# A change to a kernel

A Trainium2 kernel in Tile for eight cores. Each change is traced through the code before it is run; then its result is given, and at the end why.

## The inputs

From the reference program:

~~~python
D_MODEL = 1024
BATCH = 1
SEQ = 512
DEPTH = 1
N_ATTN_HEADS = 8
HEAD_DIM = 64
ATTN_WIDTH = N_ATTN_HEADS * HEAD_DIM
MOBA_BLOCK = 256
MOBA_TOPK = 3
MOBA_Q_BLOCK = 64
N_SGU_GROUPS = 8
SGU_GROUP_DIM = 64
SGU_WIDTH = N_SGU_GROUPS * SGU_GROUP_DIM
SGU_CHUNK = 128
D_FF = 2816
CONV_WIDTH = 3
N_MOD = 6
EPS = 1e-6
IN_WIDTH = 3 * ATTN_WIDTH + 2 * SGU_WIDTH + 2 * D_MODEL
kernel_name = 'hybrid_moba_gmlp_convffn_adaln'
_drawn_inputs = setup_float32
def setup_float32(seed: int = 0) -> dict:
    key = jax.random.key(0)
    ks = jax.random.split(key, 18)
    def nrm(k, shape, scale):
        return jax.random.normal(k, shape, jnp.float32) * scale
    L = DEPTH
    return {
        'x': nrm(ks[0], (BATCH, SEQ, D_MODEL), 1.0),
        'c': nrm(ks[1], (BATCH, D_MODEL), 1.0),
        'w_mod': nrm(ks[2], (L, D_MODEL, N_MOD * D_MODEL), 0.5 * D_MODEL ** -0.5),
        'b_mod': nrm(ks[3], (L, N_MOD * D_MODEL), 0.02),
        'g_mix': 1.0 + nrm(ks[4], (L, D_MODEL), 0.05),
        'w_in': nrm(ks[5], (L, D_MODEL, IN_WIDTH), D_MODEL ** -0.5),
        'g_sgu': 1.0 + nrm(ks[6], (L, SGU_WIDTH), 0.05),
        'w_sgu_s': nrm(ks[7], (L, N_SGU_GROUPS, SGU_CHUNK, SGU_CHUNK), SGU_CHUNK ** -0.5),
        'b_sgu_s': 1.0 + nrm(ks[8], (L, N_SGU_GROUPS, SGU_CHUNK), 0.1),
        'w_attn_br': nrm(ks[9], (L, ATTN_WIDTH, D_MODEL), ATTN_WIDTH ** -0.5),
        'w_sgu_br': nrm(ks[10], (L, SGU_WIDTH, D_MODEL), SGU_WIDTH ** -0.5),
        'w_out': nrm(ks[11], (L, D_MODEL, D_MODEL), D_MODEL ** -0.5),
        'g_ffn': 1.0 + nrm(ks[12], (L, D_MODEL), 0.05),
        'w_up': nrm(ks[13], (L, D_MODEL, 2 * D_FF), D_MODEL ** -0.5),
        'w_conv': nrm(ks[14], (L, CONV_WIDTH, 2 * D_FF), CONV_WIDTH ** -0.5),
        'b_conv': nrm(ks[15], (L, 2 * D_FF), 0.02),
        'w_down': nrm(ks[16], (L, D_FF, D_MODEL), D_FF ** -0.5),
        'g_final': 1.0 + nrm(ks[17], (D_MODEL,), 0.05),
    }
def setup_float32(seed=0):
    import zlib
    import numpy as np
    out = dict(_drawn_inputs(seed))
    spreads = {}
    factors = {'b_mod': 2.904,
     'g_mix': 6.102,
     'g_sgu': 8.0,
     'b_sgu_s': 5.113,
     'g_ffn': 4.069,
     'b_conv': 8.0}
    for name, (base, spread) in spreads.items():
        noise = np.random.default_rng([zlib.crc32(name.encode()), seed]).standard_normal(out[name].shape)
        drawn = base * np.exp(spread * noise) if base else spread * noise
        out[name] = jnp.asarray(drawn.astype(out[name].dtype))
    for name, factor in factors.items():
        out[name] = (out[name] * factor).astype(out[name].dtype)
    return out
def setup_inputs():
    return {k: jnp.asarray(v).astype(jnp.bfloat16) for k, v in setup_float32(0).items()}
~~~

## The kernel

This version passes the check below.

~~~python
import concourse.bass as bass
from concourse.libnrt import PhysicalAddress, get_dma_mask_from_physical, logical_to_physical_core_id
from concourse import mybir
BF = mybir.dt.bfloat16
F32 = mybir.dt.float32
ACT = mybir.ActivationFunctionType
ALU = mybir.AluOpType
AX = mybir.AxisListType
SEQ8 = ("core_a", "core_b", "hbm")
EPS = 1e-6
NEG = -1e30
SYNC = mybir.DependencyInfo(mybir.DependencyClass.Sync, mybir.DependencyReason.DATA)
BLK = [(0, 128), (128, 128), (256, 96)]
def input_shard_spec():
    return {
        "x": (None, SEQ8, None),
        "c": (None, SEQ8),
        "w_mod": (None, SEQ8, None),
        "w_down": (None, SEQ8, None),
        "w_attn_br": (None, None, SEQ8),
        "w_sgu_br": (None, None, SEQ8),
        "w_out": (None, SEQ8, None),
        "g_sgu": (None, SEQ8),
        "w_sgu_s": (None, SEQ8, None, None),
        "b_sgu_s": (None, SEQ8, None),
    }
def kernel(tc, ins, outs):
    nc = tc.nc
    V, S, G, T, P = nc.vector, nc.scalar, nc.gpsimd, nc.tensor, nc.sync
    x, c, w_mod, b_mod, g_mix = ins["x"], ins["c"], ins["w_mod"], ins["b_mod"], ins["g_mix"]
    w_in, g_sgu, w_sgu, b_sgu = ins["w_in"], ins["g_sgu"], ins["w_sgu_s"], ins["b_sgu_s"]
    w_ab, w_sb, w_out, g_ffn = ins["w_attn_br"], ins["w_sgu_br"], ins["w_out"], ins["g_ffn"]
    w_up, w_conv, b_conv, w_down, g_fin = ins["w_up"], ins["w_conv"], ins["b_conv"], ins["w_down"], ins["g_final"]
    out = outs[0]
    from contextlib import ExitStack
    es = ExitStack()
    cp = es.enter_context(tc.sbuf_pool(name="cp", bufs=1))
    psp = es.enter_context(tc.psum_pool(name="psp", bufs=1))
    def sb(shape, dt, name):
        return cp.tile(shape, dt, name=name)
    bank = [0]
    order8 = (5, 6, 2, 4, 3, 0, 1, 7)
    def ps(dt=F32, b=None):
        if b is None:
            b = order8[bank[0] % 8]; bank[0] += 1
        return psp.tile([128, 512 if dt == F32 else 1024], dt, name=f"ps{b}", tag=f"b{b}")
    E = mybir.EngineType
    es.enter_context(tc.manual_schedule(engines={E.PE, E.Activation, E.DVE, E.SP, E.Pool}))
    def gate(load, inst):
        tc.add_manual_dep(load.ins, inst.ins.name, SYNC, reason="keep the DMA queues free for the exchange")
        return load
    c_sb = sb([128, 1], BF, "c_sb")
    x_sb = sb([64, 1024], BF, "x_sb")
    wmod = sb([128, 6144], BF, "wmod")
    vec_sb = sb([48, 128], BF, "vec_sb")
    gmx_sb = sb([8, 128], BF, "gmx_sb")
    gff_sb = sb([8, 128], BF, "gff_sb")
    win = sb([128, 8, 576], BF, "win")
    P.dma_start(out=x_sb[:], in_=x[0, :, :])
    S.dma_start(out=c_sb[:], in_=c[0, :].rearrange("(p o) -> p o", o=1))
    S.preload_act_table(ACT.Abs_reciprocal_sqrt)
    P.dma_start(out=wmod[:, 0:2048], in_=w_mod[0, :, 0:2048])
    S.dma_start(out=vec_sb[:], in_=b_mod[0, :].rearrange("(j p) -> j p", p=128))
    pid = nc.sync.partition_id()
    def load_win(dst, col, n):
        return P.dma_start(out=win[:, :, dst:dst + n],
                           in_=w_in[0, :, bass.ds(pid * n + col, n)].rearrange("(c p) n -> p c n", p=128))
    load_win(0, 0, 64)
    load_win(64, 512, 64)
    P.dma_start(out=gmx_sb[:], in_=g_mix[0, :].rearrange("(j p) -> j p", p=128))
    idf = sb([128, 128], F32, "idf")
    idb = sb([128, 128], BF, "idb")
    ones = sb([128, 128], BF, "ones")
    zer = sb([128, 512], BF, "zer")
    mskN = sb([128, 128], BF, "mskN")
    mskT = sb([128, 128], BF, "mskT")
    tri = sb([128, 128], BF, "tri")
    mhalf = sb([128, 4], F32, "mhalf")
    epsT = sb([128, 1], F32, "epsT")
    qT = sb([128, 512], BF, "qT"); kT = sb([128, 512], BF, "kT")
    vaug = sb([128, 4, 65], BF, "vaug")
    m16 = sb([128, 16], F32, "m16")
    esel = sb([128, 2, 32], BF, "esel")
    pair = sb([128, 128], F32, "pair")
    G.memset(idf[:], 0.0)
    G.affine_select(out=idf[:], in_=idf[:], compare_op=ALU.not_equal, fill=1.0, base=0, pattern=[[-1, 128]], channel_multiplier=1)
    V.memset(zer[:], 0.0)
    V.memset(ones[:], 1.0)
    V.memset(mhalf[:], -0.5)
    V.memset(epsT[:], EPS)
    G.memset(mskN[:], 0.0)
    G.affine_select(out=mskN[:], in_=mskN[:], compare_op=ALU.is_ge, fill=NEG, base=0, pattern=[[-1, 128]], channel_multiplier=1)
    G.memset(mskT[:], 0.0)
    G.affine_select(out=mskT[:], in_=mskT[:], compare_op=ALU.is_ge, fill=NEG, base=0, pattern=[[1, 128]], channel_multiplier=-1)
    G.memset(tri[:], 1.0)
    G.affine_select(out=tri[:], in_=tri[:], compare_op=ALU.is_ge, fill=0.0, base=0, pattern=[[1, 128]], channel_multiplier=-1)
    def warm(n):
        pwm = ps()
        for _ in range(n):
            T.matmul(pwm[:], lhsT=zer[:, 0:128], rhs=zer[:], start=True, stop=True, skip_group_check=True)
    modA_s = sb([128, 16], F32, "modA_s"); modA_d = sb([128, 8, 16], F32, "modA_d")
    modM_s = sb([128, 24], F32, "modM_s"); modM_d = sb([128, 8, 24], F32, "modM_d")
    modG_s = sb([1, 1024], BF, "modG_s"); modG_d = sb([8, 1024], BF, "modG_d")
    xn_s = [sb([128, 256], BF, f"xn_s{i}") for i in range(2)]
    xn_d = [sb([128, 8, 256], BF, f"xn_d{i}") for i in range(2)]
    ss_s = sb([128, 4], F32, "ss_s"); ss_d = sb([128, 8, 4], F32, "ss_d")
    gt_s = sb([128, 2, 512], BF, "gt_s")
    at_s = [sb([128, 256], BF, f"at_s{i}") for i in range(2)]
    at_d = [sb([128, 8, 256], BF, f"at_d{i}") for i in range(2)]
    z_s = [sb([128, 1024], BF, f"z_s{i}") for i in range(4)]
    z_d = [sb([128, 1024], BF, f"z_d{i}") for i in range(4)]
    h2_s = [sb([128, 256], BF, f"h2_s{i}") for i in range(2)]
    h2_d = [sb([128, 8, 256], BF, f"h2_d{i}") for i in range(2)]
    y_s = [sb([128, 1024], BF, f"y_s{i}") for i in range(4)]
    y_d = [sb([128, 1024], BF, f"y_d{i}") for i in range(4)]
    o_s = [sb([128, 256], BF, f"o_s{i}") for i in range(2)]
    o_d = [sb([128, 8, 256], BF, f"o_d{i}") for i in range(2)]
    for t in o_d:
        V.memset(t[:], 0.0)
    cc = es.enter_context(tc.collective(
        replica_groups=[list(range(8))], sems=23,
        shared_outs=[t[:] for t in (modA_d, modM_d, modG_d, *xn_d, ss_d, *at_d, *z_d, *h2_d, *y_d, *o_d)]))
    nsem = [0]
    def gather(d, s, pat="R p f -> S p R f"):
        sem = cc.sems[nsem[0]]; nsem[0] += 1
        inc = cc.remote_dma_broadcast_einops(d, s, remote_sem=sem, repeat=pat)
        cc.wait_inc(sem, inc, acquire=[d])
    def a2a(d, s, pat="R p (S s) -> S p R s"):
        sem = cc.sems[nsem[0]]; nsem[0] += 1
        inc = cc.remote_dma_broadcast_einops(d, s, remote_sem=sem, rearrange=pat)
        cc.wait_inc(sem, inc, acquire=[d])
    sqx = sb([64, 1024], BF, "sqx"); ssx = sb([64, 2], F32, "ssx"); rsx = sb([64, 1], F32, "rsx")
    tnh = sb([128, 1], F32, "tnh"); chalf = sb([128, 1], F32, "chalf"); cact = sb([128, 1], BF, "cact")
    warm(9)
    V.tensor_scalar(chalf[:], c_sb[:], 0.5, None, ALU.mult)
    V.scalar_tensor_tensor(sqx[:, 512:1024], x_sb[:, 512:1024], 1.0 / 1024, x_sb[:, 512:1024], ALU.mult, ALU.mult, accum_out=ssx[:, 1:2])
    S.activation(sqx[:, 0:512], x_sb[:, 0:512], ACT.Square, scale=1.0 / 32, accum_out=ssx[:, 0:1])
    ssq = sb([64, 1], F32, "ssq")
    V.tensor_tensor(ssq[:], ssx[:, 0:1], ssx[:, 1:2], ALU.add)
    V.tensor_copy(idb[:], idf[:])
    S.activation(rsx[:], ssq[:], ACT.Abs_reciprocal_sqrt, bias=epsT[0:64])
    S.preload_act_table(ACT.Gelu_apprx_tanh)
    S.activation(tnh[:], c_sb[:], ACT.Tanh, scale=0.5)
    xn = sb([64, 1024], BF, "xn")
    def mod_mm(j0, n, pm=None):
        pm = pm or ps()
        for j in range(n):
            T.matmul(pm[:, j:j + 1], lhsT=wmod[:, (j0 + j) * 128:(j0 + j + 1) * 128], rhs=cact[:],
                     start=(j == 0), stop=True, skip_group_check=True)
        return pm
    vec = sb([128, 56], F32, "vec")
    b8 = sb([128, 48], F32, "b8")
    vt = ps(BF)
    T.transpose(vt[:, 0:48], vec_sb[:], idb[0:48, 0:48])
    pt = [ps(BF) for _ in range(2)]
    for h in range(2):
        V.tensor_scalar(xn[:, 512 * h:512 * h + 512], x_sb[:, 512 * h:512 * h + 512], rsx[:], None, ALU.mult)
        for k in range(4):
            kk = 4 * h + k
            T.transpose(pt[h][:, k * 64:k * 64 + 64], xn[:, kk * 128:kk * 128 + 128], idb[0:64, 0:64])
    warm(2)
    V.tensor_copy(xn_s[0][:], pt[0][:, 0:256])
    last_xn = V.tensor_copy(xn_s[1][:], pt[1][:, 0:256])
    V.scalar_tensor_tensor(cact[:], tnh[:], 1.0, chalf[:], ALU.add, ALU.mult)
    V.tensor_copy(vec[:, 0:48], vt[:, 0:48])
    V.tensor_scalar(b8[:], vec[:, 0:48], 0.125, None, ALU.mult)
    pmA = mod_mm(0, 16)
    last_modA = V.tensor_tensor(modA_s[:], pmA[:, 0:16], b8[:, 0:16], ALU.add)
    gather(xn_d[0][:], xn_s[0][:])
    gather(modA_d[:], modA_s[:])
    gather(xn_d[1][:], xn_s[1][:])
    mA = sb([128, 16], F32, "mA")
    mMF = sb([128, 24], F32, "mMF")
    mM = mMF[:, 0:8]; mF = mMF[:, 8:24]
    wbr = sb([128, 8, 128], BF, "wbr")
    wo = sb([128, 1024], BF, "wo")
    cv = sb([8, 352], BF, "cv")
    gate(load_win(128, 2048, 64), last_modA)
    load_win(192, 1536, 64)
    load_win(256, 1024, 64)
    load_win(320, 2560, 128)
    load_win(448, 3584, 128)
    wsg = sb([128, 128], BF, "wsg")
    bsg = sb([128, 1], BF, "bsg")
    gsg = sb([128, 64], BF, "gsg")
    P.dma_start(out=wsg[:], in_=w_sgu[0, 0, :, :])
    P.dma_start(out=bsg[:], in_=b_sgu[0, 0, :].rearrange("(p o) -> p o", o=1))
    P.dma_start(out=gsg[:], in_=g_sgu[0:1, :].broadcast_to([128, 64]))
    P.dma_start(out=gff_sb[:], in_=g_ffn[0, :].rearrange("(j p) -> j p", p=128))
    load_mod = lambda j0, n: P.dma_start(out=wmod[:, 128 * j0:128 * (j0 + n)], in_=w_mod[0, :, 128 * j0:128 * (j0 + n)])
    def load_wbr(i, w):
        return P.dma_start(out=wbr[64 * i:64 * i + 64], in_=w[0, :, :].rearrange("(r p) n -> p r n", p=64))
    load_wbr(0, w_ab)
    load_mod = lambda j0, n: P.dma_start(out=wmod[:, 128 * j0:128 * (j0 + n)], in_=w_mod[0, :, 128 * j0:128 * (j0 + n)])
    bgf = sb([1, 1024], BF, "bgf")
    eighth = sb([1, 1], BF, "eighth")
    pt2 = ps(BF)
    for k in range(8):
        T.transpose(pt2[:, k * 64:k * 64 + 64], x_sb[:, k * 128:k * 128 + 128], idb[0:64, 0:64])
    pg1 = ps(BF)
    T.transpose(pg1[:, 0:8], gmx_sb[:], idb[0:8, 0:8])
    V.tensor_copy(vec[:, 48:56], pg1[:, 0:8])
    xT = sb([128, 8, 64], F32, "xT")
    S.activation(xT[:].rearrange("p a b -> p (a b)"), pt2[:, 0:512], ACT.Copy)
    V.memset(qT[64:128, :], 0.0)
    V.memset(kT[64:128, :], 0.0)
    V.memset(vaug[:], 1.0)
    V.tensor_reduce(mA[:], modA_d[:].rearrange("p r f -> p f r"), AX.X, ALU.add)
    A1 = sb([128, 8], F32, "A1")
    V.scalar_tensor_tensor(A1[:], mA[:, 8:16], 1.0, vec[:, 48:56], ALU.add, ALU.mult)
    hT = sb([128, 8, 512], BF, "hT")
    for k in range(8):
        xnv = xn_d[k // 4][:].rearrange("p r (c s) -> p c r s", c=4)[:, k % 4]
        hk = hT[:, k].rearrange("p (r s) -> p r s", r=8)
        if k in (2, 5):
            S.activation(hk, xnv, ACT.Identity, scale=A1[:, k:k + 1], bias=mA[:, k:k + 1])
        else:
            V.tensor_scalar(hk, xnv, A1[:, k:k + 1], mA[:, k:k + 1], ALU.mult, ALU.add)
    warm(7)
    pq = ps(b=0); pk = ps(b=1)
    for i, k in enumerate((0, 1, 2, 3, 4, 6, 5, 7)):
        T.matmul(pq[0:64, :], lhsT=win[:, k, 0:64], rhs=hT[:, k], start=(i == 0), stop=(i == 7))
        T.matmul(pk[64:128, :], lhsT=win[:, k, 64:128], rhs=hT[:, k], start=(i == 0), stop=(i == 7))
    S.activation(qT[0:64, :], pq[0:64, :], ACT.Copy, scale=0.125)
    V.tensor_copy(kT[0:64, :], pk[64:128, :])
    def nat(p, t, w, c0, n, st):
        for k in range(8):
            T.matmul(p[:, w:w + n], lhsT=hT[:, k, t * 128:t * 128 + 128], rhs=win[:, k, c0:c0 + n],
                     start=(k == 0 and st), stop=(k == 7), skip_group_check=True)
    gvu = sb([128, 4, 128], F32, "gvu")
    sqv = sb([128, 4, 64], F32, "sqv")
    negm = sb([128, 4], F32, "negm")
    dg = sb([128, 512], BF, "dg")
    wsgT = sb([128, 128], BF, "wsgT")
    gff = sb([128, 8], F32, "gff")
    cvT = sb([128, 3, 8], F32, "cvT")
    PT = [sb([128, 384], BF, "PT0"), sb([128, 4, 256], BF, "PT1")]
    ssr = sb([128, 4], F32, "ssr"); rsv = sb([128, 4], F32, "rsv")
    vsn = sb([128, 4, 64], BF, "vsn")
    comb = sb([128, 4, 128], BF, "comb")
    rec = sb([128, 4, 1], F32, "rec")
    def score(i, b):
        p = ps(b=b)
        n = (i + 1) * 128
        T.matmul(p[:, 0:n], lhsT=qT[:, i * 128:n], rhs=kT[:, 0:n], start=True, stop=False, skip_group_check=True)
        T.matmul(p[:, i * 128:n], lhsT=idb[:], rhs=mskN[:], start=False, stop=True, skip_group_check=True)
        return p
    def row_max(i, p):
        V.tensor_reduce(negm[:, i:i + 1], p[:, 0:(i + 1) * 128], AX.X, ALU.max, negate=True)
    def diag(i):
        V.tensor_scalar(dg[:, i * 128:i * 128 + 128], idb[:], negm[:, i:i + 1], None, ALU.mult)
    def square(t):
        return V.scalar_tensor_tensor(sqv[:, t], gvu[:, t, 0:64], 1.0, gvu[:, t, 0:64], ALU.mult, ALU.mult, accum_out=ss_s[:, t:t + 1])
    def score_T(p, o, kt, c0, first):
        c0 = max(c0, kt * 128)
        n = (256 if c0 < 256 else 512) - c0
        T.matmul(p[:, o:o + n], lhsT=kT[:, kt * 128:kt * 128 + 128], rhs=qT[:, c0:c0 + n], start=first, stop=False, skip_group_check=True)
        T.matmul(p[:, o:o + n], lhsT=ones[:], rhs=dg[:, c0:c0 + n], start=False, stop=kt * 128 < c0, skip_group_check=True)
        if c0 == kt * 128:
            T.matmul(p[:, o:o + 128], lhsT=idb[:], rhs=mskT[:], start=False, stop=True, skip_group_check=True)
    pv = [ps(b=2), ps(b=5)]
    pS = {}
    for u in range(2):
        for t in range(2):
            nat(pv[u], 2 * u + t, t * 128, 128, 128, t == 0)
        for i, b in (((1, 3), (0, 4)), ((3, 6), (2, 7)))[u]:
            pS[i] = score(i, b)
    for u in range(2):
        S.activation(gvu[:, 2 * u:2 * u + 2], pv[u][:, 0:256].rearrange("p (t n) -> p t n", t=2), ACT.Gelu_apprx_tanh)
    S.preload_act_table(ACT.Exp)
    row_max(1, pS[1]); row_max(0, pS[0])
    diag(1); diag(0)
    for t in range(4):
        last_ss = square(t)
    gather(ss_d[:], ss_s[:])
    gate(load_wbr(1, w_sb), last_ss)
    load_mod(16, 24)
    row_max(3, pS[3]); row_max(2, pS[2])
    diag(3); diag(2)
    pT0 = ps(b=3)
    score_T(pT0, 0, 0, 0, True)
    score_T(pT0, 256, 1, 0, False)
    S.activation(PT[0][:], pT0[:, 0:384], ACT.Exp)
    pvv = ps(b=0)
    for t in range(4):
        nat(pvv, t, t * 64, 256, 64, t == 0)
    V.tensor_reduce(ssr[:], ss_d[:].rearrange("p r f -> p f r"), AX.X, ALU.add)
    V.tensor_scalar(ssr[:], ssr[:], 1.0 / 512, EPS, ALU.mult, ALU.add)
    G.tensor_tensor(rsv[:], ssr[:], mhalf[:], ALU.pow)
    V.tensor_copy(vaug[:, :, 0:64], pvv[:, 0:256].rearrange("p (t n) -> p t n", t=4))
    pg = [ps(b=2), ps(b=4)]
    def gate_mm(g, ks):
        for k in ks:
            T.matmul(pg[g][:], lhsT=win[:, k, 320 + 128 * g:448 + 128 * g], rhs=hT[:, k], start=(k == 0), stop=(k == 7))
    gate_mm(0, range(0, 2))
    pT1 = [ps(b=5), ps(b=6)]
    for kt in range(4):
        score_T(pT1[kt // 2], 256 * (kt % 2), kt, 256, kt % 2 == 0)
    S.activation(PT[1][:, 0:2].rearrange("p a b -> p (a b)"), pT1[0][:], ACT.Exp)
    S.activation(PT[1][:, 2:4].rearrange("p a b -> p (a b)")[:, 0:384], pT1[1][:, 0:384], ACT.Exp)
    pw = ps(BF, b=1)
    T.transpose(pw[:, 0:128], wsg[:], idb[:])
    T.transpose(pw[:, 128:136], gff_sb[:], idb[0:8, 0:8])
    V.tensor_tensor(wsgT[:], pw[:, 0:128], tri[:], ALU.mult)
    V.tensor_copy(gff[:], pw[:, 128:136])
    def keysT(i, kt):
        if i < 2:
            o = 256 * kt + 128 * (i - kt)
            return PT[0][:, o:o + 128]
        o = 128 * (i - max(kt, 2))
        return PT[1][:, kt, o:o + 128]
    po = [ps(b=7), ps(b=1)]
    pmx = [ps(b=3), ps(b=5)]
    psg = [ps(BF, b=0), ps(BF, b=6)]
    pov = [p[:, 0:130].rearrange("p (t n) -> p t n", t=2) for p in po]
    ts = [slice(0, 2), slice(2, 4)]
    def values(u):
        for j in range(2):
            i = 2 * u + j
            for kt in range(i + 1):
                T.matmul(po[u][:, j * 65:j * 65 + 65], lhsT=keysT(i, kt), rhs=vaug[:, kt],
                         start=(j == 0 and kt == 0), stop=(kt == i), skip_group_check=True)
    def head(u):
        V.reciprocal(rec[:, ts[u]], pov[u][:, :, 64:65])
        V.tensor_tensor(comb[:, ts[u], 0:64], pov[u][:, :, 0:64], rec[:, ts[u]].broadcast_to([128, 2, 64]), ALU.mult)
    def sgu_norm(u):
        for t in range(2 * u, 2 * u + 2):
            V.scalar_tensor_tensor(vsn[:, t], gvu[:, t, 0:64], rsv[:, t:t + 1], gsg[:], ALU.mult, ALU.mult)
    def sgu_mix(u):
        T.matmul(pmx[u][:, 0:128], lhsT=wsgT[:], rhs=vsn[:, ts[u]].rearrange("p t n -> p (t n)"), start=True, stop=True)
    def sgu_out(u):
        V.scalar_tensor_tensor(comb[:, ts[u], 64:128], pmx[u][:, 0:128].rearrange("p (t n) -> p t n", t=2), bsg[:], gvu[:, ts[u], 64:128], ALU.add, ALU.mult)
    def flip(u):
        for j in range(2):
            T.transpose(psg[u][:, j * 128:j * 128 + 128], comb[:, 2 * u + j], idb[:])
    values(0); head(0)
    gate_mm(0, range(2, 5))
    sgu_norm(0); sgu_mix(0); sgu_norm(1); sgu_out(0)
    values(1); head(1)
    gate_mm(0, range(5, 6))
    flip(0)
    S.activation(at_s[0][:], psg[0][:, 0:256], ACT.Copy, scale=0.5)
    gather(at_d[0][:], at_s[0][:])
    gate_mm(0, range(6, 7))
    sgu_mix(1); sgu_out(1)
    gate_mm(0, range(7, 8))
    flip(1)
    last_at = S.activation(at_s[1][:], psg[1][:, 0:256], ACT.Copy, scale=0.5)
    gather(at_d[1][:], at_s[1][:])
    S.activation(gt_s[:, 0], pg[0][:], ACT.Tanh, scale=0.5)
    gate_mm(1, range(0, 3))
    gate_mm(1, range(3, 8))
    S.activation(gt_s[:, 1], pg[1][:], ACT.Tanh, scale=0.5)
    S.preload_act_table(ACT.Abs_reciprocal_sqrt)
    pmM = mod_mm(16, 24, ps(b=5))
    V.tensor_tensor(modM_s[:], pmM[:, 0:24], b8[:, 16:40], ALU.add)
    gather(modM_d[:], modM_s[:])
    V.memset(esel[:], 0.0)
    V.memset(eighth[:], 0.125)
    V.tensor_reduce(m16[:], idb[:].rearrange("p (r i) -> p i r", i=16), AX.X, ALU.add)
    V.tensor_reduce(pair[:, 0:32], idf[:].rearrange("p (r i) -> p i r", i=32), AX.X, ALU.add)
    for u in range(2):
        V.tensor_copy(esel[:, u, 16 * u:16 * u + 16], m16[:])
    for u in range(1, 4):
        V.tensor_copy(pair[:, 32 * u:32 * u + 32], pair[:, 0:32])
    wup = sb([128, 8, 704], BF, "wup")
    wdn = sb([128, 3, 1024], BF, "wdn")
    gfb = sb([128, 256], BF, "gfb")
    def load_wup(kh, h):
        return P.dma_start(out=wup[:, 4 * kh:4 * kh + 4, 352 * h:352 * h + 352],
                           in_=w_up[0, 512 * kh:512 * kh + 512, bass.ds(pid * 352 + 2816 * h, 352)].rearrange("(c p) n -> p c n", p=128))
    gate(P.dma_start(out=wo[:], in_=w_out[0, :, :]), last_at)
    load_mod(40, 8)
    P.dma_start(out=bgf[:], in_=b_mod[0:1, 5120:6144])
    for h in range(2):
        P.dma_start(out=cv[4 * h:4 * h + 3, :], in_=w_conv[0, :, bass.ds(pid * 352 + 2816 * h, 352)])
        P.dma_start(out=cv[4 * h + 3:4 * h + 4, :], in_=b_conv[0:1, bass.ds(pid * 352 + 2816 * h, 352)])
    load_wup(0, 0)
    load_wup(0, 1)
    load_wup(1, 0)
    mT = sb([128, 512], BF, "mT")
    A2 = sb([128, 8], F32, "A2")
    m1 = [sb([128, 256], BF, f"m1{u}") for u in range(2)]
    m2 = [sb([128, 256], BF, f"m2{u}") for u in range(2)]
    for u in range(2):
        pa = ps(b=(3, 1)[u]); pb = ps(b=(0, 7)[u])
        for r in range(8):
            T.matmul(pa[:, 0:256], lhsT=wbr[0:64, r], rhs=at_d[u][0:64, r], start=(r == 0), stop=(r == 7))
            T.matmul(pb[:, 0:256], lhsT=wbr[64:128, r], rhs=at_d[u][64:128, r], start=(r == 0), stop=(r == 7))
        cs = slice(256 * u, 256 * u + 256)
        V.scalar_tensor_tensor(m1[u][:], gt_s[:, 0, cs], 1.0, pa[:, 0:256], ALU.add, ALU.mult)
        V.scalar_tensor_tensor(m2[u][:], gt_s[:, 1, cs], 1.0, pb[:, 0:256], ALU.add, ALU.mult)
        rows = lambda a: a[:].rearrange("p (r t i) -> p r t i", t=4, i=16)
        V.tensor_tensor(mT[:].rearrange("p (t r i) -> p r t i", t=4, i=16)[:, 4 * u:4 * u + 4], rows(m1[u]), rows(m2[u]), ALU.add)
    V.tensor_reduce(mMF[:], modM_d[:].rearrange("p r f -> p f r"), AX.X, ALU.add)
    V.scalar_tensor_tensor(A2[:], mF[:, 8:16], 1.0, gff[:], ALU.add, ALU.mult)
    for t in range(4):
        for h in range(2):
            pz = ps()
            T.matmul(pz[:], lhsT=mT[:, 128 * t:128 * t + 128], rhs=wo[:, 512 * h:512 * h + 512], start=True, stop=True)
            dst = z_s[t][:, 512 * h:512 * h + 512]
            if h:
                last_z = V.tensor_copy(dst, pz[:])
            else:
                S.activation(dst, pz[:], ACT.Copy)
        a2a(z_d[t][:], z_s[t][:], "R (S i) f -> S (R i) f")
    gate(load_wup(1, 1), last_z)
    P.dma_start(out=wdn[:, 0], in_=w_down[0, 0:128, :])
    pgr = [ps() for _ in range(2)]
    for h in range(2):
        T.matmul(pgr[h][0:1, :], lhsT=cact[:], rhs=wmod[:, 5120 + 512 * h:5632 + 512 * h], start=True, stop=False)
        T.matmul(pgr[h][0:1, :], lhsT=eighth[:], rhs=bgf[:, 512 * h:512 * h + 512], start=False, stop=True)
        S.activation(modG_s[:, 512 * h:512 * h + 512], pgr[h][0:1, :], ACT.Copy)
    gather(modG_d[:], modG_s[:], "R p f -> S (R p) f")
    x2 = sb([128, 8, 64], F32, "x2")
    xg = sb([128, 2, 8, 32], F32, "xg")
    sq2 = sb([128, 2, 8, 32], BF, "sq2")
    x2A = sb([128, 2, 8, 32], F32, "x2A")
    h2t = sb([128, 2, 8, 32], F32, "h2t")
    rs2 = sb([128, 2, 32], F32, "rs2")
    pc = ps(BF)
    for b, (o, n) in enumerate(BLK):
        T.transpose(pc[0:n, b * 8:b * 8 + 8], cv[:, o:o + n], idb[0:8, 0:8])
    S.activation(cvT[:, 0:2].rearrange("p b f -> p (b f)"), pc[:, 0:16], ACT.Copy)
    S.activation(cvT[0:96, 2], pc[0:96, 16:24], ACT.Copy)
    cols = lambda v: v.unsqueeze(2).broadcast_to([128, 8, 32])
    sl2 = [slice(0, 32), slice(32, 64)]
    def sums(a):
        pw2 = ps()
        for t in range(2):
            for cb in range(8):
                T.matmul(pw2[:, cb * 32 + 16 * t:cb * 32 + 16 * t + 16], lhsT=z_d[2 * a + t][:, cb * 128:cb * 128 + 128],
                         rhs=esel[:, 0, 0:16], start=(t == 0 and cb == 0), stop=(t == 1), skip_group_check=True)
        V.tensor_tensor(xg[:, a], pw2[:, 0:256].rearrange("p (c s) -> p c s", c=8), cols(mM), ALU.mult)
        V.tensor_tensor(x2[:, :, sl2[a]], xg[:, a], xT[:, :, sl2[a]], ALU.add)
        S.activation(sq2[:, a], x2[:, :, sl2[a]], ACT.Square)
    def scaled(a):
        V.tensor_tensor(x2A[:, a], x2[:, :, sl2[a]], cols(A2), ALU.mult)
    def sumsq(a):
        pss = ps()
        for b in range(8):
            T.matmul(pss[:, 0:32], lhsT=ones[:], rhs=sq2[:, a, b], start=(b == 0), stop=(b == 7))
        S.activation(rs2[:, a], pss[:, 0:32], ACT.Abs_reciprocal_sqrt, scale=1.0 / 1024, bias=epsT[:])
    def normed(a):
        V.tensor_tensor(h2t[:, a], x2A[:, a], rs2[:, a].unsqueeze(1).broadcast_to([128, 8, 32]), ALU.mult)
        inst = V.tensor_tensor(h2_s[a][:].rearrange("p (c s) -> p c s", c=8), h2t[:, a], cols(mF[:, 0:8]), ALU.add)
        gather(h2_d[a][:], h2_s[a][:])
        return inst
    sums(0); scaled(0)
    warm(2)
    sums(1)
    sumsq(0)
    normed(0)
    warm(2)
    scaled(1); sumsq(1)
    last_h2 = normed(1)
    S.preload_act_table(ACT.Silu)
    gbc = sb([128, 1024], BF, "gbc")
    wdg = sb([128, 3, 1024], BF, "wdg")
    pgb = [ps() for _ in range(2)]
    for h in range(2):
        T.matmul(pgb[h][:], lhsT=ones[0:8, :], rhs=modG_d[:, 512 * h:512 * h + 512], start=True, stop=True)
        S.activation(gbc[:, 512 * h:512 * h + 512], pgb[h][:], ACT.Copy)
    warm(5)
    gate(P.dma_start(out=wdn[:, 1], in_=w_down[0, 128:256, :]), last_h2)
    P.dma_start(out=wdn[0:96, 2], in_=w_down[0, 256:352, :])
    for q in range(4):
        P.dma_start(out=gfb[32 * q:32 * q + 32, :], in_=g_fin[256 * q:256 * q + 256].rearrange("(o n) -> o n", o=1).broadcast_to([32, 256]))
    def fold_gate(b):
        n = BLK[b][1]
        V.tensor_tensor(wdg[0:n, b], wdn[0:n, b], gbc[0:n], ALU.mult)
    hv = [h[:].rearrange("p r (c s) -> p c r s", c=8) for h in h2_d]
    ff = [sb([128, 512], BF, f"ff{b}") for b in range(3)]
    ta = [[sb([128, 512], F32, f"t{b}{g}") for g in range(2)] for b in range(2)]
    sl = [sb([128, 512], F32, f"sl{b}") for b in range(2)]
    def up(pu, b, g, a):
        o, n = BLK[b]
        w = lambda k: wup[:, k, 352 * g + o:352 * g + o + n]
        half = lambda a: pu[0:n].rearrange("p (r a s) -> p a r s", r=8, a=2)[:, a]
        for a in ((0, 1) if a is None else (a,)):
            for k in range(8):
                T.matmul(half(a), lhsT=w(k), rhs=hv[a][:, k], start=(k == 0), stop=(k == 7), skip_group_check=True)
    def conv(pu, b, g):
        o, n = BLK[b]
        tt = ta[b % 2][g]
        w = lambda i: cvT[0:n, b, 4 * g + i:4 * g + i + 1]
        S.activation(tt[0:n], pu[0:n], ACT.Identity, scale=w(2), bias=w(3))
        V.scalar_tensor_tensor(tt[0:n, 1:], pu[0:n, 0:511], w(1), tt[0:n, 1:], ALU.mult, ALU.add)
        V.scalar_tensor_tensor(tt[0:n, 2:], pu[0:n, 0:510], w(0), tt[0:n, 2:], ALU.mult, ALU.add)
    def glu(b):
        n = BLK[b][1]
        S.activation(sl[b % 2][0:n], ta[b % 2][0][0:n], ACT.Silu)
        rows = lambda a: a.rearrange("p (r t i) -> p r t i", t=4, i=16)
        (V if b == 2 else G).tensor_tensor(ff[b][0:n].rearrange("p (t r i) -> p r t i", t=4, i=16), rows(sl[b % 2][0:n]), rows(ta[b % 2][1][0:n]), ALU.mult)
    for b in range(3):
        pus = [ps() for _ in range(2)]
        if b == 0:
            for g in range(2):
                up(pus[g], b, g, 0)
        for g in range(2):
            up(pus[g], b, g, 1 if b == 0 else None)
            conv(pus[g], b, g)
            if g == 1 - b // 2:
                fold_gate(b)
        glu(b)
    S.preload_act_table(ACT.Abs_reciprocal_sqrt)
    def down(py, t, h, bs):
        for b in bs:
            n = BLK[b][1]
            T.matmul(py[:], lhsT=ff[b][0:n, 128 * t:128 * t + 128],
                     rhs=wdg[0:n, b, 512 * h:512 * h + 512], start=(b == 0), stop=(b == 2))
    order = [(t, h) for t in range(4) for h in range(2)]
    pys = {}
    for t, h in order[0:6]:
        pys[t, h] = ps()
        down(pys[t, h], t, h, (0, 1))
    pF = []
    def residual(a):
        pF.append(ps())
        for cb in range(8):
            hp = 32 * (cb // 2)
            T.matmul(pF[a][hp:hp + 32, (cb % 2) * 128:(cb % 2) * 128 + 128], lhsT=x2[:, cb, 32 * a:32 * a + 32], rhs=idf[:],
                     start=(cb % 2 == 0), stop=False, skip_group_check=True)
    residual(0)
    residual(1)
    for t, h in order:
        if (t, h) not in pys:
            pys[t, h] = ps()
            down(pys[t, h], t, h, (0, 1))
        down(pys[t, h], t, h, (2,))
        dst = y_s[t][:, 512 * h:512 * h + 512]
        if h:
            V.tensor_copy(dst, pys[t, h][:])
        else:
            S.activation(dst, pys[t, h][:], ACT.Copy)
        if h:
            a2a(y_d[t][:], y_s[t][:], "R (S i) f -> S (R i) f")
    rs3 = [sb([128, 1], F32, f"rs3{a}") for a in range(2)]
    ss3 = [sb([128, 1], F32, f"ss3{a}") for a in range(2)]
    sq3 = sb([128, 256], BF, "sq3")
    for a in range(2):
        for u in range(2):
            for q in range(4):
                T.matmul(pF[a][32 * q:32 * q + 32, 0:256], lhsT=esel[:, u], rhs=y_d[2 * a + u][:, 256 * q:256 * q + 256],
                         start=False, stop=(u == 1), skip_group_check=True)
        S.activation(sq3[:], pF[a][:, 0:256], ACT.Square, accum_out=ss3[a][:])
        pz = ps()
        T.matmul(pz[:, 0:1], lhsT=pair[:], rhs=ss3[a][:], start=True, stop=True)
        S.activation(rs3[a][:], pz[:, 0:1], ACT.Abs_reciprocal_sqrt, scale=1.0 / 1024, bias=epsT[:])
        V.scalar_tensor_tensor(o_s[a][:], pF[a][:, 0:256], rs3[a][:], gfb[:], ALU.mult, ALU.mult)
    def route(arm, a, b):
        base = arm.logical - arm.logical % 8
        src, dst = (logical_to_physical_core_id(base + q, arm.node_id_4) for q in (a, b))
        mask = get_dma_mask_from_physical(src, dst)
        return PhysicalAddress.from_phys(dst, node_id=arm.node_id_4), mask, bin(mask).count("1")
    osem = cc.sems[nsem[0]:nsem[0] + 2]
    for arm in tc.SwitchCoreId([E.Pool], n=128):
        r = arm.logical % 8
        to, mask, _ = route(arm, r, 0)
        for j in range(2):
            cc.remote_dma(o_d[j][:, r], o_s[j][:], remote_sem=osem[j], pid=to.pnc, routing_id=to.rid, dma_engine_mask=mask)
        if r == 0:
            total = sum(route(arm, q, 0)[2] for q in range(8))
            for j in range(2):
                cc.wait_inc(osem[j], total, acquire=[o_d[j][:]])
    ov = out[0].rearrange("(r a s) (q n) -> a q s r n", r=8, a=2, q=4)
    for a in range(2):
        for q in range(4):
            (P if q % 2 else S).dma_start(out=ov[a, q], in_=o_d[a][32 * q:32 * q + 32])
    es.close()
~~~

## The check

Each version is built for the chip and then run in the instruction-level simulator with its race detector on. The run must end, and the outputs must be finite and agree with the reference within bounds. A version can fail by a data race, a semaphore race, a deadlock, NaN or inf, wrong values, a read of memory that it has not written, or a refusal by the build. The simulator fills memory that was never written with NaN and refuses most reads of bytes that still belong to an earlier tile. Tile gives a tile its slot at its first write; tiles of one tag take their slots in the order in which the code first writes them, while other ready work may be reordered; a deadlock over slots is found when the kernel is built.

## Change 1, to the kernel above

~~~diff
--- before.py
+++ after.py
@@ -288,21 +288,16 @@
     V.tensor_scalar(ssr[:], ssr[:], 1.0 / 512, EPS, ALU.mult, ALU.add)
     G.tensor_tensor(rsv[:], ssr[:], mhalf[:], ALU.pow)
     V.tensor_copy(vaug[:, :, 0:64], pvv[:, 0:256].rearrange("p (t n) -> p t n", t=4))
+    pw = ps(BF, b=1)
+    T.transpose(pw[:, 0:128], wsg[:], idb[:])
+    T.transpose(pw[:, 128:136], gff_sb[:], idb[0:8, 0:8])
+    V.tensor_tensor(wsgT[:], pw[:, 0:128], tri[:], ALU.mult)
+    V.tensor_copy(gff[:], pw[:, 128:136])
     pg = [ps(b=2), ps(b=4)]
     def gate_mm(g, ks):
         for k in ks:
             T.matmul(pg[g][:], lhsT=win[:, k, 320 + 128 * g:448 + 128 * g], rhs=hT[:, k], start=(k == 0), stop=(k == 7))
     gate_mm(0, range(0, 2))
-    pT1 = [ps(b=5), ps(b=6)]
-    for kt in range(4):
-        score_T(pT1[kt // 2], 256 * (kt % 2), kt, 256, kt % 2 == 0)
-    S.activation(PT[1][:, 0:2].rearrange("p a b -> p (a b)"), pT1[0][:], ACT.Exp)
-    S.activation(PT[1][:, 2:4].rearrange("p a b -> p (a b)")[:, 0:384], pT1[1][:, 0:384], ACT.Exp)
-    pw = ps(BF, b=1)
-    T.transpose(pw[:, 0:128], wsg[:], idb[:])
-    T.transpose(pw[:, 128:136], gff_sb[:], idb[0:8, 0:8])
-    V.tensor_tensor(wsgT[:], pw[:, 0:128], tri[:], ALU.mult)
-    V.tensor_copy(gff[:], pw[:, 128:136])
     def keysT(i, kt):
         if i < 2:
             o = 256 * kt + 128 * (i - kt)
@@ -333,28 +328,29 @@
     def flip(u):
         for j in range(2):
             T.transpose(psg[u][:, j * 128:j * 128 + 128], comb[:, 2 * u + j], idb[:])
-    values(0); head(0)
-    gate_mm(0, range(2, 5))
-    sgu_norm(0); sgu_mix(0); sgu_norm(1); sgu_out(0)
-    values(1); head(1)
-    gate_mm(0, range(5, 6))
+    values(0)
+    pT1 = [ps(b=5), ps(b=6)]
+    for kt in range(4):
+        score_T(pT1[kt // 2], 256 * (kt % 2), kt, 256, kt % 2 == 0)
+    S.activation(PT[1][:, 0:2].rearrange("p a b -> p (a b)"), pT1[0][:], ACT.Exp)
+    S.activation(PT[1][:, 2:4].rearrange("p a b -> p (a b)")[:, 0:384], pT1[1][:, 0:384], ACT.Exp)
+    head(0); sgu_norm(0); sgu_mix(0); sgu_norm(1); sgu_out(0)
+    gate_mm(0, range(2, 4))
+    sgu_mix(1); sgu_out(1)
     flip(0)
     S.activation(at_s[0][:], psg[0][:, 0:256], ACT.Copy, scale=0.5)
     gather(at_d[0][:], at_s[0][:])
-    gate_mm(0, range(6, 7))
-    sgu_mix(1); sgu_out(1)
-    gate_mm(0, range(7, 8))
+    values(1); head(1)
+    gate_mm(0, range(4, 6))
     flip(1)
     last_at = S.activation(at_s[1][:], psg[1][:, 0:256], ACT.Copy, scale=0.5)
     gather(at_d[1][:], at_s[1][:])
+    gate_mm(0, range(6, 8))
     S.activation(gt_s[:, 0], pg[0][:], ACT.Tanh, scale=0.5)
     gate_mm(1, range(0, 3))
     gate_mm(1, range(3, 8))
     S.activation(gt_s[:, 1], pg[1][:], ACT.Tanh, scale=0.5)
     S.preload_act_table(ACT.Abs_reciprocal_sqrt)
-    pmM = mod_mm(16, 24, ps(b=5))
-    V.tensor_tensor(modM_s[:], pmM[:, 0:24], b8[:, 16:40], ALU.add)
-    gather(modM_d[:], modM_s[:])
     V.memset(esel[:], 0.0)
     V.memset(eighth[:], 0.125)
     V.tensor_reduce(m16[:], idb[:].rearrange("p (r i) -> p i r", i=16), AX.X, ALU.add)
@@ -392,8 +388,9 @@
         V.scalar_tensor_tensor(m2[u][:], gt_s[:, 1, cs], 1.0, pb[:, 0:256], ALU.add, ALU.mult)
         rows = lambda a: a[:].rearrange("p (r t i) -> p r t i", t=4, i=16)
         V.tensor_tensor(mT[:].rearrange("p (t r i) -> p r t i", t=4, i=16)[:, 4 * u:4 * u + 4], rows(m1[u]), rows(m2[u]), ALU.add)
-    V.tensor_reduce(mMF[:], modM_d[:].rearrange("p r f -> p f r"), AX.X, ALU.add)
-    V.scalar_tensor_tensor(A2[:], mF[:, 8:16], 1.0, gff[:], ALU.add, ALU.mult)
+    pmM = mod_mm(16, 24, ps(b=5))
+    V.tensor_tensor(modM_s[:], pmM[:, 0:24], b8[:, 16:40], ALU.add)
+    gather(modM_d[:], modM_s[:])
     for t in range(4):
         for h in range(2):
             pz = ps()
@@ -406,6 +403,8 @@
         a2a(z_d[t][:], z_s[t][:], "R (S i) f -> S (R i) f")
     gate(load_wup(1, 1), last_z)
     P.dma_start(out=wdn[:, 0], in_=w_down[0, 0:128, :])
+    V.tensor_reduce(mMF[:], modM_d[:].rearrange("p r f -> p f r"), AX.X, ALU.add)
+    V.scalar_tensor_tensor(A2[:], mF[:, 8:16], 1.0, gff[:], ALU.add, ALU.mult)
     pgr = [ps() for _ in range(2)]
     for h in range(2):
         T.matmul(pgr[h][0:1, :], lhsT=cact[:], rhs=wmod[:, 5120 + 512 * h:5632 + 512 * h], start=True, stop=False)
@@ -433,6 +432,7 @@
                          rhs=esel[:, 0, 0:16], start=(t == 0 and cb == 0), stop=(t == 1), skip_group_check=True)
         V.tensor_tensor(xg[:, a], pw2[:, 0:256].rearrange("p (c s) -> p c s", c=8), cols(mM), ALU.mult)
         V.tensor_tensor(x2[:, :, sl2[a]], xg[:, a], xT[:, :, sl2[a]], ALU.add)
+    def sq(a):
         S.activation(sq2[:, a], x2[:, :, sl2[a]], ACT.Square)
     def scaled(a):
         V.tensor_tensor(x2A[:, a], x2[:, :, sl2[a]], cols(A2), ALU.mult)
@@ -446,15 +446,24 @@
         inst = V.tensor_tensor(h2_s[a][:].rearrange("p (c s) -> p c s", c=8), h2t[:, a], cols(mF[:, 0:8]), ALU.add)
         gather(h2_d[a][:], h2_s[a][:])
         return inst
-    sums(0); scaled(0)
+    sums(0); sq(0); scaled(0)
     warm(2)
     sums(1)
-    sumsq(0)
+    sumsq(0); sq(1)
     normed(0)
-    warm(2)
+    warm(1)
     scaled(1); sumsq(1)
     last_h2 = normed(1)
     S.preload_act_table(ACT.Silu)
+    pF = []
+    def residual(a):
+        pF.append(ps())
+        for cb in range(8):
+            hp = 32 * (cb // 2)
+            T.matmul(pF[a][hp:hp + 32, (cb % 2) * 128:(cb % 2) * 128 + 128], lhsT=x2[:, cb, 32 * a:32 * a + 32], rhs=idf[:],
+                     start=(cb % 2 == 0), stop=False, skip_group_check=True)
+    residual(0)
+    residual(1)
     gbc = sb([128, 1024], BF, "gbc")
     wdg = sb([128, 3, 1024], BF, "wdg")
     pgb = [ps() for _ in range(2)]
@@ -514,15 +523,6 @@
     for t, h in order[0:6]:
         pys[t, h] = ps()
         down(pys[t, h], t, h, (0, 1))
-    pF = []
-    def residual(a):
-        pF.append(ps())
-        for cb in range(8):
-            hp = 32 * (cb // 2)
-            T.matmul(pF[a][hp:hp + 32, (cb % 2) * 128:(cb % 2) * 128 + 128], lhsT=x2[:, cb, 32 * a:32 * a + 32], rhs=idf[:],
-                     start=(cb % 2 == 0), stop=False, skip_group_check=True)
-    residual(0)
-    residual(1)
     for t, h in order:
         if (t, h) not in pys:
             pys[t, h] = ps()
~~~

### Trace

1. Hunks in order.
   - (a) The `pw` block (tag b1: two transposes, `wsgT`, `gff`) moves ahead of `pg`. The `pT1` block (tags b5, b6, `PT[1]`) leaves this place.
   - (b) `values(0)` comes first, then `pT1`, its `score_T` calls and two Exps. Then come `head(0)`, the sgu work, `gate_mm(0, ...)` in slices 2-4, 4-6 and 6-8, and `values(1)` after `flip(0)`. `pmM` (b5), `modM_s` and its gather leave.
   - (c) `pmM`, `modM_s` and the gather reappear after the branch loop. The `mMF` reduce and `A2` leave.
   - (d) `mMF` and `A2` reappear after the z loop.
   - (e) The Square leaves `sums` and becomes `sq(a)`.
   - (f) The order around `sums` changes, the second `warm(2)` becomes `warm(1)`, and `pF` with `residual(0)` and `residual(1)` is placed before `pgb`.
   - (g) The old `residual` block between the two down loops goes.

2. Hunk (a), bank b1. Earlier tile on b1: `pk`, read last by `V.tensor_copy(kT[0:64, :], pk[64:128, :])`, which comes well before. `wsg` and `gff_sb` were loaded on the SP queue ahead of this. The next b1 tile, `po[1]`, is first written in `values(1)`, after both DVE reads of `pw` in program order. Closed.

3. Hunk (b), tags b5, b6, b7 and b3. Question: `pT1` is now created after `pmx` and `psg`, which share b5 and b6; does that invert the slots? A slot is taken at first write.
   - b5: `pv[1]` (read by the Gelu), then `pT1[0]` (`score_T`), then `pmx[1]` (`sgu_mix(1)`).
   - b6: `pS[3]` (`row_max(3)`), then `pT1[1]`, then `psg[1]` in `flip(1)`.
   - b7: `pS[2]`, then `po[0]`.
   - b3: `pT0`, read by Exp into `PT[0]`, then `pmx[0]`.

   In each chain the earlier tile's last reader precedes the later tile's first writer in code order, and reaches no result of that later tile. Closed.

4. Hunk (b), data. `values(0)` reads `keysT` for i = 0, 1, which is `PT[0]` only, and `vaug`, both already written. `values(1)` for i = 2 and 3 reads `PT[1]`:
   - `PT[1][:, 0:2]` is filled whole.
   - For `kt` 2, `o` is 0 and 128; for `kt` 3, `o` is 0. With `[:, 0:384]` these are flat columns 0-255 and 256-383 of the second pair, so they are written.

   `flip(0)` reads `comb` 0 and 1, written by `head(0)` and `sgu_out(0)`. `sgu_mix(1)` follows `sgu_norm(1)`. `flip(1)` follows `head(1)` and `sgu_out(1)`. The gate slices 0-2, 2-4, 4-6, 6-8 cover k = 0..7 once each, with `start` at 0 and `stop` at 7, on b2, which no other tile touches in between. The Tanh follows the last slice. Closed.

5. Hunks (c) and (d), the modM exchange. `mod_mm(16, 24, ...)` reads `wmod` columns 2048-5119; `load_mod(16, 24)` filled them, and `load_mod(40, 8)` writes 5120-6143, which is disjoint. b5 was last read by `sgu_out(1)`. The gather takes its `cc.sems` entry through `nsem` in the same relative order against the later a2a calls. `V.tensor_reduce(mMF[:], ...)` follows `acquire=[d]` on `modM_d`, and `mM`, `A2` and `mF[:, 0:8]` are first used in `sums`, `scaled` and `normed`, all later. `b8` and `gff` exist. Closed.

6. Hunk (e). `sq(0)` follows `sums(0)` and comes before `sumsq(0)`; `sq(1)` follows `sums(1)` and comes before `sumsq(1)`. `sq2[:, a]` is written before each read. On Activation, `sq(1)` follows the reciprocal root of `sumsq(0)`, and neither needs the other. Closed.

7. Hunk (f), early residual. Inputs: `x2` is complete after `sums(1)`, and `idf` is set up at the top. The tiles are accumulated open (`stop=False`) and are finished only by the last `esel` matmuls. Question: does any matmul group in between take the same bank? `ps()` takes `order8[bank[0] % 8]` blindly, so the calls are counted.
   - `warm(9)` 0, `vt` 1, `pt` 2-3, `warm(2)` 4, `pmA` 5, `pt2` 6, `pg1` 7, `warm(7)` 8. Calls with `b=` do not count.
   - z loop, eight `pz`: 9-16. `pgr` 17-18, `pc` 19.
   - `sums(0)` 20, `warm(2)` 21, `sums(1)` 22, `sumsq(0)` 23, `warm(1)` 24, `sumsq(1)` 25.
   - `pF[0]` 26, so 26 % 8 = 2, bank 2. `pF[1]` 27, index 3, bank 4.
   - `pgb` 28, 29 (banks 3, 0). `warm(5)` 30 (bank 1).
   - b = 0: `pus` 31, 32 (banks 7, 5).
   - b = 1: `pus` 33 (bank 6), 34 (index 2, bank 2).
   - b = 2: `pus` 35 (bank 4), 36 (bank 3).

8. Number 34 is `pus[1]` of b = 1, tag `b2`, the tag of `pF[0]`. The pool is `psum_pool(name="psp", bufs=1)`, so there is one slot per tag. The first write of that tile is the first matmul of `up(pus[1], 1, 1, None)`, which must wait until `pF[0]` is released.

   The accessors of `pF[0]` that must finish are, in the last loop with a = 0, the matmuls `T.matmul(pF[a][32 * q:32 * q + 32, 0:256], lhsT=esel[:, u], rhs=y_d[2 * a + u]...`, the Square `S.activation(sq3[:], pF[a][:, 0:256], ...)` and `V.scalar_tensor_tensor(o_s[a][:], pF[a][:, 0:256], ...)`.

9. Could those go ahead of the waiting matmul? `tc.manual_schedule(engines={E.PE, ...})` names PE, so its code order stands, and the `esel` matmuls sit behind the `up` matmul on the same queue. The Trainium skill (TensorE page) says matmuls start and complete in program order; only weight loads are pulled ahead. Data forbids it too: `y_d[0]` needs `y_s[0]`, which needs `down` with `ff[1]` and `ff[2]`, and `ff[1]` needs this very `pus[1]` through `conv` and `glu`. So `up` waits on the release of `pF[0]`, and that release waits on `up`. The cycle exists whatever the timing.

10. Hunk (g), cross-check with the earlier placement. There the numbers run `pgb` 26-27, `warm` 28, `pus` 29-34, six `pys` 35-40, `pF` 41, 42 (banks 6, 2), the last two `pys` 43, 44 (banks 4, 3) and the final `pz` 45, 46 (banks 0, 1). No call after `pF` came back to bank 6 or 2, so the count is consistent with a passing kernel. In the new order the held pair also meets number 35 on bank 4, which would be a second cycle of the same kind.

11. Weighing. The reordering of attention, the modM exchange and `sq` close. The held `pF` banks do not: the rotation wraps onto bank 2 at the second `pus` of the second block, with one slot per tag. No schedule avoids it, and slot deadlocks are detected while the kernel is built, so no simulated value comes first. No build rule on operands is broken by the moved lines. The forecast is a deadlock between the first `up` matmul into tag `b2` and the release of `pF[0]`.

Verdict before the run: it deadlocks (chance of passing: 2 in 100).

### Result

The version deadlocked.

~~~text
concourse.bass_interp.DeadlockException: Deadlock detected!
Tile ps2_874 (needed by I-894, InstMatmult from kernel.py::491) is waiting for a slot of tag 'b2' of pool 'psp' (bufs=1); all of that tag's slots are held by ps2_783.
If the tiles on a line above must be live at the same time, raise bufs= for their tag or give some of them another tag.
Core 0, ins I-895, InstMatmult from kernel.py::491 deadlocked waiting for instruction I-894, InstMatmult from kernel.py::491 to start in instruction I-895
Core 0, ins I-896, InstMatmult from kernel.py::491 deadlocked waiting for instruction I-895, InstMatmult from kernel.py::491 to start in instruction I-896
Core 0, ins I-903, InstMatmult from kernel.py::491 deadlocked waiting for instruction I-901, InstMatmult from kernels/tile_own_2
~~~

## Trying a fix

Steps 7 and 8 found it: ps2_783 is pF[0], still open, and ps2_874, first written by I-894, is pus[1] of b = 1. This repair keeps both held banks, 2 and 4, out of every later ps(), step 10's number 35 included.

~~~diff
--- before.py
+++ after.py
@@ -43,5 +43,5 @@
     def ps(dt=F32, b=None):
         if b is None:
-            b = order8[bank[0] % 8]; bank[0] += 1
+            b = order8[bank[0] % len(order8)]; bank[0] += 1
         return psp.tile([128, 512 if dt == F32 else 1024], dt, name=f"ps{b}", tag=f"b{b}")
     E = mybir.EngineType
@@ -465,4 +465,5 @@
     residual(0)
     residual(1)
+    order8 = (1, 7, 5, 6, 3, 0)
     gbc = sb([128, 1024], BF, "gbc")
     wdg = sb([128, 3, 1024], BF, "wdg")
~~~

From number 28 the banks run 3, 0, 1, 7, 5, 6 and repeat, so none meets pF. Number 34 takes bank 3 after the gbc copy and 35 bank 0. The first six pys fill all six banks; 43 and 44 reuse 7 and 5 after pys[0, 0] and pys[0, 1] are copied, and the final pz take 6 and 3. The new risk is a fault elsewhere in the reordered attention that the deadlock hid; steps 3 to 6 hold on a recount. Chance of passing: 91 in 100.

The patched version passed the check.

The pass confirms that keeping banks 2 and 4 out of the later calls removes both cycles, and that the moved lines of steps 2 to 6 hold in the simulator; the patched version was not run on a chip. The patch cures the fault and keeps all of change 1. It gives up two banks for the rotated tiles from `pgb` on, which share six.

## Why change 1 failed

The deciding rule is in the message and the pool's `bufs=1`: a tag's one slot is not given again while its tile is live. `pF[0]` is opened with `stop=False` and last read for `o_s[0]`, and `ps()` does not look at what is still open.

In the passing kernel the late place of `residual` protected these lines: `pF` were calls 41 and 42 (banks 6, 2), and only 43 to 46 followed, on banks 4, 3, 0, 1.

On a chip. The build stops while the instructions are being ordered, so no program exists and nothing reaches a chip.

The trace in hindsight. Steps 7 to 9, which decide the forecast, hold: a recount of calls 26, 27, 34 and 35 gives banks 2, 4, 2, 4, while step 10's 41 to 46 give 6, 2, 4, 3, 0, 1.

Step 9's "so its code order stands" rests on a reading of `manual_schedule`, but the dependence of `y_d` on `ff[1]` closes the cycle without it.

The second cycle that step 10 named, call 35 on bank 4, was not reached in the failing version. The patched version excludes it too, since its six-entry `order8` has neither 2 nor 4. The failure stops before the simulator tests steps 2 to 6; the patched version keeps those lines and passed the check.

To carry over. When an accumulator left open is moved earlier in a kernel that picks PSUM tags by a rotating counter with `bufs=1`, count the later rotated calls, and the calls that name a bank, and look at each that returns to its tag. The build deadlocks when an access of the accumulator that is still to come depends, by data or by the order of an engine's queue, on the first write of that tile.
